# A change to a kernel

A Trainium2 kernel in raw Bass. Each change is traced through the code before it is run; then its result is given, and at the end why.

## The inputs

From the reference program:

~~~python
D_MODEL = 1024
BATCH = 1
SEQ = 256
DEPTH = 2
N_HEADS = 16
HEAD_DIM = D_MODEL // N_HEADS
N_MIXERS = 2
GRID_W = 64
NA_ROWS = 8
NA_COLS = 16
DIL_GROUPS = ((128, 1), (512, 4), (2048, 16))
N_GROUPS = len(DIL_GROUPS)
BAND_BLOCK = 128
D_FF = -(-8 * D_MODEL // (3 * 256)) * 256
RMS_EPS = 1e-6
NEG_INF = -1e30
N_A_LAYERS = (DEPTH + 1) // 2
N_B_LAYERS = DEPTH // 2
D_MIX = D_MODEL
GROUP_W = D_MIX // 4
HEAD_DIM_2 = 64
GLA_HEADS = GROUP_W // HEAD_DIM_2
GLA_GATE_RANK = 16
GLA_GATE_NORMALIZER = 16.0
GLA_CHUNK = 64
FOX_HEADS = GROUP_W // HEAD_DIM_2
FOX_BLOCK = 128
SSM_HEADS = GROUP_W // HEAD_DIM_2
SSM_HEAD_DIM = HEAD_DIM_2
SSM_GROUPS = 2
SSM_STATE = 128
SSM_CONV = 4
SSM_CHUNK = 128
SSM_XBC = GROUP_W + 2 * SSM_GROUPS * SSM_STATE
SC_GROUPS = 4
SC_CONV = 3
D_FF_2 = 2816
EPS = 1e-6
GLA_COLS = 4 * GROUP_W + GLA_GATE_RANK
FOX_COLS = 3 * GROUP_W + FOX_HEADS
SSM_COLS = GROUP_W + SSM_XBC + SSM_HEADS
SC_COLS = 3 * GROUP_W
_drawn_inputs = setup_inputs
def setup_inputs(seed=0):
    out = dict(first_inputs(seed))
    for name, value in second_inputs(seed + 1).items():
        if name != "x":
            out[name + "_2"] = value
    return out
def setup_inputs(seed=0):
    import zlib
    import numpy as np
    out = dict(_drawn_inputs(seed))
    spreads = {}
    factors = {'norm_ffn_post': 2.782,
     'ffn1_norm_2': 8.0,
     'mix_norm_2': 3.292,
     'gla_b_gate_2': 6.726,
     'gla_norm_2': 28.487,
     'fox_b_forget_2': 14.021,
     'fox_q_norm_2': 8.0,
     'fox_k_norm_2': 8.0,
     'fox_out_norm_2': 53.327,
     'ssm_conv_b_2': 19.191,
     'ssm_D_2': 26.72,
     'ssm_norm_2': 54.885,
     'sc_out_norm_2': 57.078,
     'ffn2_norm_2': 8.0}
    for name, (base, spread) in spreads.items():
        noise = np.random.default_rng([zlib.crc32(name.encode()), seed]).standard_normal(out[name].shape)
        drawn = base * np.exp(spread * noise) if base else spread * noise
        out[name] = jnp.asarray(drawn.astype(out[name].dtype))
    for name, factor in factors.items():
        out[name] = (out[name] * factor).astype(out[name].dtype)
    return out
~~~

## The kernel

This version passes the check below. Parts that the changes do not touch are left out, as marked.

~~~python
from contextlib import ExitStack
import numpy as np
from concourse import mybir
F32 = mybir.dt.float32
FR = mybir.dt.float32r
U32 = mybir.dt.uint32
ALU = mybir.AluOpType
ACT = mybir.ActivationFunctionType
AX = mybir.AxisListType
D = 1024
S = 256
FF = 2816
NF = FF // 128
NK = 8
NH = 16
RAW = 3
RING = 4
PW = 2048
NEG = -1e30
# ... lines 20 to 91 left out
class Signal:
# ... lines 93 to 96 left out
        self.at = {}
        self.known = False
    def up(self, *names):
        self.n += self.by
        for name in names:
            self.at[name if isinstance(name, tuple) else (name,)] = self.n
        return self.sem, self.by
    def of(self, *name):
        return self.sem, self.at[name] if self.known else 1
class Line:
    def __init__(self, on):
        self.on = on
        self.passed = {}
    def wait_ge(self, sem, n):
        if self.passed.get(sem.name, 0) < n:
            self.passed[sem.name] = n
            self.on.wait_ge(sem, n)
# ... lines 114 to 120 left out
         ("mix_norm_2", 0), ("ffn2_norm_2", 0), ("ffn1_norm_2", 1), ("mix_norm_2", 1), ("ffn2_norm_2", 1)]
BASE = [0, 16, 49, 89, 122, 155, 174, 207, 240, 259, 292]
# ... lines 123 to 128 stand in the diff
    with ctx:
        def sb(name, shape, dt=F32, align=32):
            return ctx.enter_context(nc.sbuf_tensor(name, shape, dt, align_bytes=align))
        def signal(name, by=1):
            return Signal(ctx.enter_context(nc.semaphore(name)), by)
# ... lines 134 to 142 left out
        xs = sb("xs", [128, 2, D], F32, 1024)
        xx = sb("xx", [128, NK, 2, S], FR)
        xh, xl = xx[:, :, 0, :], xx[:, :, 1, :]
        raw = [sb(f"raw{i}", [128, PW]) for i in range(RAW)]
        wh = [sb(f"wh{i}", [128, PW], FR) for i in range(RING)]
        wl = [sb(f"wl{i}", [128, PW], FR) for i in range(RING)]
        def arena(specs):
            c = ExitStack()
            made = {}
            with c:
                for name, shape, dt in specs:
                    made[name] = c.enter_context(nc.sbuf_tensor(name, shape, dt))
            return made
# ... lines 156 to 165 stand in the diff
                    ("drb", [128, S], F32)])
        AD["doh"], AD["dol"] = AD["dxp"][:, 0, :, :], AD["dxp"][:, 1, :, :]
        AD["dgb"] = AD["dD"][:, :, :].rearrange("p a b -> p (a b)")
        AD["dtmp"] = AD["dB"][:, 0:2, :]
        AD["dsj"] = AD["dq"][:, 0:4, :].rearrange("p (a b) c -> p a (b c)", a=2)
        AF = arena([("fhh", [128, NF, S], FR), ("fhl", [128, NF, S], FR),
                    ("fs", [128, 2, S], F32), ("ft", [128, 2, S], F32), ("fg", [128, 2, 512], F32), ("fh", [128, 3, S], F32),
                    ("fgb", [128, D], F32), ("ftm", [128, 2, D], F32), ("fsj", [128, 2, D], F32),
                    ("fth", [128, 2, 512], F32)])
        AH = arena([("hce", [128, 6, S], F32), ("hqa", [128, 2, S], F32), ("hg3", [128, 512], F32),
                    ("hg4", [128, 512], F32)] + att_of("h") +
# ... lines 177 to 186 left out
        H = AH
        cvf = H["hcv"][:, :, :].rearrange("p a b -> p (a b)")
        Xs, LS = H["hxn"][:, 0, 512:1024], H["hxn"][:, 1, :]
# ... lines 190 to 192 left out
        fo = H["hxn"][:, 0, 0:512].rearrange("p (a b) -> p a b", a=2)
        NL, NFR = H["hSS"][:, 0, :].rearrange("p (t n) -> p t n", t=2), H["hSS"][:, 1, :]
        P = [ctx.enter_context(nc.psum_tensor(f"P{i}", [128, 512], F32)) for i in range(8)]
        s_raw = [signal(f"s_raw{i}", 16) for i in range(RAW)]
# ... lines 197 to 202 stand in the diff
        mm, tx, ta, th = (signal(n) for n in ("pe_proj", "pe_turn", "pe_att", "pe_mix"))
        hi, ax, aa, af, ah = (signal(n) for n in ("act_wh", "act_x", "act_att", "act_ffn", "act_mix"))
        lo, vx, va, vf, vh = (signal(n) for n in ("dve_wl", "dve_x", "dve_att", "dve_ffn", "dve_mix"))
        gx, ga, gh = (signal(n) for n in ("pool_r", "pool_bias", "pool_mix"))
# ... lines 207 to 220 left out
        ident = cst_("ident", 128)
# ... lines 222 to 224 left out
        one = cst_("one")
# ... lines 226 to 229 left out
        PL = plan()
# ... lines 231 to 233 left out
        def halfs(hf):
            return slice(hf * 512, hf * 512 + 512)
        def toks(t):
            return slice(t * 128, t * 128 + 128)
        def far(ap):
# ... lines 239 to 244 stand in the diff
            return (7, 0, 1)[n % 3]
        def obank(f):
            return 7 if f == 7 else 6
        def dbanks(s):
            return (0, 1, 4, 5) if s == 0 else (0, 7, 4, 5)
        def fbanks(s, j):
# ... lines 251 to 257 stand in the diff
               0: (H["fg3"][:, :, :], H["fg4"][:, :, :]), 6: (xx[:, 6, :, :], xx[:, 7, :, :])}
        YOP = {c: tuple(flat(v) for v in vs) for c, vs in YOP.items()}
        NPA, NTA = ([AN[n + str(h)] for h in range(2)] for n in ("npA", "ntA"))
        DPA, DTA = ([AD[n + str(h)] for h in range(2)] for n in ("dpA", "dtA"))
        def sp_program(e):
            q = Line(e)
            def fetch(m):
                if m >= RAW:
                    q.wait_ge(*hi.of(m - RAW))
                    q.wait_ge(*lo.of(m - RAW))
                w = width(m)
                q.on.dma_start(raw[m % RAW][:, 0:w], w_all[m, :, 0:w]).then_inc(*s_raw[m % RAW].up(m))
            def gain_row(s, gb):
                if s:
                    q.wait_ge(*mm.of("half", s - 1, 1, 1))
                    q.wait_ge(*vx.of("lo", s, 1, 7))
                    q.wait_ge(*ax.of("sq", s, 1, 1))
                q.on.dma_start(gb, post[POST[s]:POST[s] + 1, :].broadcast_to([128, D])).then_inc(*s_post.up(s))
# ... lines 276 to 282 stand in the diff
            for m in range(RAW, len(PL)):
# ... lines 284 to 293 stand in the diff
                    q.wait_ge(*mm.of("half", 1, 1, 1))
                    q.wait_ge(*vx.of("lo", 2, 1, 7))
                    q.wait_ge(*ax.of("sq", 2, 1, 1))
                    q.on.dma_start(AD["dgb"][:, 0:768], dist).then_inc(*s_dist.up(0))
                if m == BASE[2] + 37:
                    q.wait_ge(*ga.of(NH - 1))
                    gain_row(2, AD["dgb"])
# ... lines 301 to 303 left out
            for h in range(2):
                for t in range(2):
                    q.wait_ge(*vx.of("x", 9, h, t))
                    q.on.dma_start(out[0, toks(t), halfs(h)], xs[:, t, halfs(h)]).then_inc(*s_out[t][h].up(0))
            for h in range(2):
                for t in range(2):
                    q.wait_ge(*s_out[t][h].of(0))
            q.wait_ge(*s_gu.of(0))
        def pe_program(e):
# ... lines 313 to 317 left out
            def mul(o, l, r, start, stop):
                return t_.on.matmul(o, l, r, start=start, stop=stop, skip_group_check=True)
            def turn(s, t, q):
                b = xbank(s, t, q)
# ... lines 322 to 328 stand in the diff
                claim(b)
                t_.wait_ge(*gx.of("r", s))
                for t in range(2):
                    k = mul(P[b][:, toks(t)], rr_[:, t:t + 1].broadcast_to([128, 128]), ident, True, True)
                k.then_inc(*tx.up(("rb", s)))
                held[b] = [(vx, "rb", s)]
            def feat(s, m, b, c0=0, c1=8, between=None):
# ... lines 336 to 341 left out
                for j in range(n):
                    o = P[b][:, j * S:(j + 1) * S]
                    for c in range(c0, c1):
                        for t in range(2):
                            t_.wait_ge(*ax.of("hi", s, t, c))
# ... lines 347 to 357 left out
            def beside(s, m, banks, c0=0, c1=8, low_first=False):
                h4 = wh[m % RING][:, :].rearrange("p (j c n) -> p j c n", j=2, c=NK)
                l4 = wl[m % RING][:, :].rearrange("p (j c n) -> p j c n", j=2, c=NK)
                def high(j, start, end):
# ... lines 362 to 365 left out
                    for c in range(c0, c1):
                        for t in range(2):
                            t_.wait_ge(*ax.of("hi", s, t, c))
# ... lines 369 to 386 left out
            def couple(s, m, banks, sig, names, between=None):
                h4 = wh[m % RING][:, :].rearrange("p (j c n) -> p j c n", j=2, c=NK)
                l4 = wl[m % RING][:, :].rearrange("p (j c n) -> p j c n", j=2, c=NK)
                for j, b in enumerate(banks):
                    claim(b)
                    t_.wait_ge(*hi.of(m))
                    for c in range(NK):
                        for t in range(2):
                            t_.wait_ge(*ax.of("hi", s, t, c))
# ... lines 396 to 421 left out
            def block(s, m, i, c, t, banks, names=(), perm=False):
# ... lines 423 to 429 left out
                else:
                    t_.wait_ge(*ax.of("hi", s, t, c))
# ... lines 432 to 559 left out
                     lambda c: (af.of("hh", s, c), vf.of("hl", s, c)), (2, 3, 4, 5), 2 if s in POST else 1, after)
            def scores_na(p):
# ... lines 562 to 571 stand in the diff
            def probs(s, n, pA, banks, place):
                for h in range(2):
                    b = banks[h]
                    claim(b)
                    t_.wait_ge(*va.of("n", s, n, h))
                    for c in range(len(place)):
                        k = t_.on.transpose(P[b][:, toks(place[c])], pA[h][:, toks(c)], ident)
                    k.then_inc(*ta.up(("t", s, n, h)))
                    held[b] = [(aa, "c", s, n, h)]
# ... lines 581 to 596 stand in the diff
                if t == 1 and i == 15:
                    turn(s + 1, 0, 1)
            def opnd_att(s):
                oh, ol = (AN["noh"], AN["nol"]) if s == 0 else (AD["doh"], AD["dol"])
                return lambda c: (oh[:, c, :], ol[:, c, :])
            def warm(b, n):
                for i in range(n):
                    t_.on.transpose(P[b][:, 0:128], ident, ident)
            def values_start(banks):
                def high(m, i, t):
                    c = 2 * m + i
                    t_.wait_ge(*ax.of("hi", 0, t, c))
# ... lines 609 to 693 left out
            def values_dil(n):
                f, t = n // 2, n % 2
                b = 6
                V_ = AD["dV"]
# ... lines 698 to 766 left out
            def hybrid(s):
# ... lines 768 to 877 left out
                def probs(f):
                    for i, b in enumerate(((3, 4), (2, 3))[f]):
                        h = 2 * f + i
                        claim(b)
                        t_.wait_ge(*ah.of("e", s, h))
                        for c in range(3):
                            k = t_.on.transpose(P[b][:, toks(c)], H["hpA" + str(i)][:, toks(c)], ident)
                        k.then_inc(*th.up(("t", s, h)))
                        held[b] = [(vh if i else ah, "c", s, h)]
# ... lines 887 to 1019 left out
            t_.wait_ge(*s_ident.of(0))
# ... lines 1021 to 1028 left out
        def act_program(e):
            a = Line(e)
            step = {"at": 0}
            def high(m):
                w, r, k = width(m), m % RAW, m % RING
                a.wait_ge(*s_raw[r].of(m))
# ... lines 1035 to 1039 left out
                a.on.activation(o, i, ACT.Copy).then_inc(*hi.up((m,)))
            def first_high(i):
                a.wait_ge(*(s_raw[0] if i else s_first).of(0))
                for hf in range(2):
                    n = slice(i * 1024 + hf * 512, i * 1024 + hf * 512 + 512)
                    a.on.activation(wh[0][:, n], raw[0][:, n], ACT.Copy).then_inc(*hi.up((0, i, hf), (0,)))
# ... lines 1046 to 1050 left out
            def enter(s):
                a.wait_ge(*mm.of("half", s - 1, 1, 1))
                a.wait_ge(*vx.of("lo", s, 1, 7))
                for h in range(2):
                    for t in range(2):
                        a.wait_ge(*ax.of("sq", s, h, t))
            def turn(s, t, q):
# ... lines 1058 to 1060 left out
                for j in range(4):
                    c = 4 * q + j
                    a.on.activation(xh[:, c, toks(t)], P[b][:, toks(j)], ACT.Identity, bias=0.0,
# ... lines 1064 to 1070 stand in the diff
                a.on.activation(dst, src, ACT.Ln).then_inc(*sig.up(name + ("ln",)))
                a.wait_ge(*sig.of(*name, "ln"))
                a.on.activation(dst, dst, ACT.Exp, bias=0.0, scale=-0.5).then_inc(*sig.up(name))
            def all_squares(s):
# ... lines 1075 to 1077 left out
                root(rr_[:, :], nw[:, 0, 0:2], ax, gx.of("v", s), "root", s)
# ... lines 1079 to 1085 left out
            def post_squares(s, h, t, banks):
                a.wait_ge(*mm.of("half", s, h, t))
                a.on.activation(SQJ[s + 1][:, t, halfs(h)], P[banks[2 * h + t]][:, :], ACT.Square, bias=0.0,
                                scale=rr_[:, t:t + 1] if s in FFNS else 1.0,
                                accum_out=ss[:, 8 + 2 * h + t:9 + 2 * h + t]).then_inc(*ax.up(("psq", s, h, t)))
# ... lines 1091 to 1134 left out
            def ffn(s):
# ... lines 1136 to 1144 left out
                def aside(j, z):
# ... lines 1146 to 1148 left out
                    a.on.activation(AF["ft"][:, z, :], P[fbanks(s, j)[z]][:, S:2 * S],
                                    ACT.Copy).then_inc(*af.up(("side", s, j, z)))
                for j in range(j0, NF):
# ... lines 1152 to 1163 left out
                    a.on.activation(AF["fhh"][:, j, :], fh[:, j % 3, :], ACT.Copy).then_inc(*af.up(("hh", s, j)))
# ... lines 1165 to 1184 left out
            def turned_probs(s, i, tA, bank, w):
# ... lines 1186 to 1188 left out
                a.on.activation(tA[:, 0:w], P[bank][:, 0:w], ACT.Copy).then_inc(*ah.up(("c", s, i)))
            def exps(s, n, pA, sm, rows, scale):
                for h in range(2):
                    a.wait_ge(*va.of("m", s, n, h))
                    if n >= 2:
                        a.wait_ge(*va.of("n", s, n - 2, h))
                    q = n % 2 * 2 + h
                    for z, (c0, w) in enumerate(rows):
                        k = a.on.activation(pA[h][:, c0:c0 + w], pA[h][:, c0:c0 + w], ACT.Exp, bias=sm[:, q, 2 + z:3 + z],
                                            scale=scale, accum_out=sm[:, q, 4 + z:5 + z])
                    k.then_inc(*aa.up(("e", s, n, h)))
            def both_probs(s, n, tA, banks, w=512):
                for h in range(2):
                    a.wait_ge(*ta.of("t", s, n, h))
                    if n:
                        a.wait_ge(*ta.of("o", s, n - 1))
# ... lines 1205 to 1211 stand in the diff
                    a.wait_ge(*ta.of("s", 0, f - 4))
                a.on.activation(AN["nq"][:, f % 4, j * S:(j + 1) * S], P[qbank(2 * f + j)][:, S:2 * S],
                                ACT.Copy).then_inc(*aa.up(("side", 0, f, j)))
            def side_dil(f, z, j):
# ... lines 1216 to 1218 left out
                o = AD["dq"][:, (f % 2) * 3 + z, j * S:(j + 1) * S]
# ... lines 1220 to 1222 left out
                a.on.activation(o, i, ACT.Copy).then_inc(*aa.up(("side", 2, f, z, j)))
            def out_dil(f):
# ... lines 1225 to 1233 stand in the diff
                exps(2, n, DPA, AD["dsmA"], ((0, 384),), 0.125)
            def drain(s, m, attend):
# ... lines 1236 to 1240 left out
            def na():
# ... lines 1242 to 1249 left out
                all_squares(0)
                ahead(5)
# ... lines 1252 to 1258 stand in the diff
                    if f >= 2:
                        probs_na(f - 2)
# ... lines 1261 to 1277 left out
            def dil():
                b0 = BASE[2]
                a.wait_ge(*s_cst.of(0))
                ahead(b0 + 5)
                enter(2)
                for z in range(3):
# ... lines 1284 to 1292 left out
                    for i in (range(2, 4) if z else range(4)):
# ... lines 1294 to 1302 left out
                        k.then_inc(*aa.up(("V", 2, z, i)))
# ... lines 1304 to 1333 left out
            def hybrid(s):
# ... lines 1335 to 1346 left out
                def flush(c):
# ... lines 1348 to 1352 left out
                    for j in range(2):
                        n = a.on.activation(YOP[c][0][:, j * S:(j + 1) * S], P[b][:, j * S:(j + 1) * S], ACT.Identity,
                                            bias=0.0, scale=par(names[c], l, j))
                    n.then_inc(*ah.up(("yh", s, c)))
                def side(dst, m, banks, z):
                    for j, b in enumerate(banks):
                        a.wait_ge(*mm.of("part", m, j))
                        a.on.activation(dst[:, j, :], P[b][:, S:2 * S], ACT.Copy).then_inc(*ah.up(("side", s, z, j)))
                def probs(h):
                    k = str(h % 2)
                    exp(s, h, H["hpA" + k], H["hsmA"], ((0, 128), (128, 256)), 1.0)
# ... lines 1364 to 1403 left out
                a.on.activation(Xs[:, :], P[1][:, :], ACT.Copy).then_inc(*ah.up(("xs", s)))
                a.wait_ge(*th.of("bt", s))
                a.on.activation(Bt_[:, :], P[2][:, 0:256], ACT.Copy).then_inc(*ah.up(("bt", s)))
                root(sm[:, 80:96], nw[:, 2, 0:16], ah, gh.of("v", s, "qk"), "root", s, "qk")
                a.wait_ge(*vh.of("nacs", s))
                a.on.activation(eac, nacs, ACT.Exp, bias=0.0, scale=-1.0).then_inc(*ah.up(("eac", s)))
# ... lines 1410 to 1412 left out
                a.on.activation(NFR, P[3][:, 0:256], ACT.Copy).then_inc(*ah.up(("nF", s)))
                ahead(m + 9)
                a.wait_ge(*vh.of("lsum", s, 0))
                a.on.activation(LS[:, halfs(0)], LS[:, halfs(0)], ACT.Exp).then_inc(*ah.up(("ls", s, 0)))
                a.wait_ge(*th.of("gu", s))
                for f in range(2):
                    n = a.on.activation(g1[:, f * S:(f + 1) * S], P[1][:, f * S:(f + 1) * S], ACT.Identity,
                                        bias=par("gla_b_gate_2", l, f), scale=1.0)
                n.then_inc(*ah.up(("g1", s)))
                a.wait_ge(*vh.of("lsum", s, 1))
                a.on.activation(LS[:, halfs(1)], LS[:, halfs(1)], ACT.Exp).then_inc(*ah.up(("ls", s, 1)))
# ... lines 1424 to 1426 left out
                a.on.activation(ST[:, :], P[4][:, 0:256], ACT.Copy).then_inc(*ah.up(("st", s)))
                a.wait_ge(*ah.of("g2a", s))
                a.on.activation(g2[:, :], g2[:, :], ACT.Exp, bias=0.0, scale=-1.0).then_inc(*ah.up(("g2e", s)))
                a.wait_ge(*ah.of("g2e", s))
                a.on.activation(g2[:, :], g2[:, :], ACT.Ln, bias=one, scale=1.0).then_inc(*ah.up(("g2l", s)))
# ... lines 1432 to 1438 left out
                a.on.activation(g3[:, :], g2[:, :], ACT.Exp, bias=0.0, scale=1.0 / 16).then_inc(*ah.up(("e3", s)))
                a.on.activation(g4[:, :], g2[:, :], ACT.Exp, bias=0.0, scale=-1.0 / 16).then_inc(*ah.up(("e4", s)))
# ... lines 1441 to 1443 left out
                a.on.activation(g5[:, :], g5[:, :], ACT.Exp, bias=0.0, scale=1.0 / 16).then_inc(*ah.up(("e5", s)))
# ... lines 1445 to 1453 left out
                a.on.activation(g1[:, :], P[1][:, :], ACT.Copy).then_inc(*ah.up(("ket", s)))
                ahead(m + 12)
                a.wait_ge(*vh.of("o", s, 3))
                a.on.activation(c2, flat(fo), ACT.Square).then_inc(*ah.up(("osq", s)))
# ... lines 1458 to 1471 left out
                for f in range(2):
                    for hb in range(2):
                        p0, c0 = 64 * hb, f * 128 + 64 * hb
# ... lines 1475 to 1479 left out
                a.on.activation(Xd[:, :], Xs[:, :], ACT.Square).then_inc(*ah.up(("ysq", s)))
# ... lines 1481 to 1486 left out
                a.on.activation(g2[:, :], P[6][:, :], ACT.Square).then_inc(*ah.up(("gsq", s)))
# ... lines 1488 to 1495 left out
                a.on.activation(Xd[:, :], c2, ACT.Square).then_inc(*ah.up(("sq", s)))
                ahead(m + 18)
                a.wait_ge(*th.of("blk", s))
                a.on.activation(Xd[:, :], P[7][:, :], ACT.Ln, bias=eps, scale=1.0).then_inc(*ah.up(("ln", s)))
                a.wait_ge(*ah.of("ln", s))
                a.on.activation(Xd[:, :], Xd[:, :], ACT.Exp, bias=0.0, scale=-0.5).then_inc(*ah.up(("sr", s)))
                a.wait_ge(*vh.of("scn", s))
                a.wait_ge(*mm.of("piece", m + 14))
                a.on.activation(YOP[6][0], c2, ACT.Copy).then_inc(*ah.up(("yh", s, 6)))
                ahead(m + 19)
# ... lines 1506 to 1512 stand in the diff
            na()
# ... lines 1514 to 1520 left out
        def dve_program(e):
            v = Line(e)
            step = {"at": 0}
            def low(m):
# ... lines 1525 to 1532 left out
                v.on.tensor_tensor(o, i, h.bitcast(F32), ALU.subtract).then_inc(*lo.up(m))
            def half_low(m, hf):
# ... lines 1535 to 1538 left out
                v.on.tensor_tensor(wl[k][:, n], raw[m % RAW][:, n], wh[k][:, n].bitcast(F32),
                                   ALU.subtract).then_inc(*lo.up((m, hf), (m,)))
                step["at"] = m + 1
            def first_low(i):
                for hf in range(2):
                    n = slice(i * 1024 + hf * 512, i * 1024 + hf * 512 + 512)
                    v.wait_ge(*hi.of(0, i, hf))
                    v.on.tensor_tensor(wl[0][:, n], raw[0][:, n], wh[0][:, n].bitcast(F32),
                                       ALU.subtract).then_inc(*lo.up((0, i, hf), (0,)))
# ... lines 1548 to 1552 left out
            def enter(s):
                v.wait_ge(*mm.of("half", s - 1, 1, 1))
                v.wait_ge(*ax.of("sq", s, 1, 1))
            def turn(s, t, q):
                b = xbank(s, t, q)
                name, l = GAINS[s]
                v.wait_ge(*ax.of("hi", s, t, 4 * q + 3))
                for j in range(4):
                    c = 4 * q + j
                    v.on.scalar_tensor_tensor(xl[:, c, toks(t)], P[b][:, toks(j)], par(name, l, c),
                                              xh[:, c, toks(t)].bitcast(F32), ALU.mult,
                                              ALU.subtract).then_inc(*vx.up(("lo", s, t, c)))
# ... lines 1565 to 1588 left out
            def gained(s, hf, t, gb, tmp, banks):
                v.wait_ge(*s_post.of(s))
                v.wait_ge(*ax.of("psq", s, hf, t))
# ... lines 1592 to 1597 left out
            def post_first(s, t, gb, tmp, banks):
                v.wait_ge(*ax.of("psq", s, 0, t))
# ... lines 1600 to 1602 left out
            def post_tile(s, t, gb, tmp, banks):
                vv, qq, dst = nw[:, 1, t:t + 1], nw[:, 1, 16 + t:17 + t], ss[:, 14 + t:15 + t]
                v.wait_ge(*ax.of("psq", s, 1, t))
                v.wait_ge(*vx.of("pre", s, t))
                v.on.scalar_tensor_tensor(vv, ss[:, 10 + t:11 + t], 1.0 / D, ss[:, 12 + t:13 + t], ALU.mult,
                                          ALU.add).then_inc(*vx.up(("pv", s, t)))
                gained(s, 1, t, gb, tmp, banks)
                v.wait_ge(*ax.of("proot", s, t))
                v.on.tensor_tensor(qq, dst, dst, ALU.mult).then_inc(*vx.up(("pq", s, t)))
                v.wait_ge(*vx.of("pq", s, t))
                v.on.scalar_tensor_tensor(qq, qq, -0.5, vv, ALU.mult, ALU.mult).then_inc(*vx.up(("pq2", s, t)))
# ... lines 1614 to 1619 stand in the diff
                                              ALU.add).then_inc(*vx.up(("x", s, q, t)))
            def post_end(s, gb, tmp, banks):
# ... lines 1622 to 1656 left out
            def ffn(s):
# ... lines 1658 to 1665 left out
                def rest(j):
                    v.wait_ge(*af.of("hh", s, j))
                    v.on.tensor_tensor(AF["fhl"][:, j, :], fh[:, j % 3, :], AF["fhh"][:, j, :].bitcast(F32),
                                       ALU.subtract).then_inc(*vf.up(("hl", s, j)))
# ... lines 1670 to 1740 left out
            def both_scores(s, n, pA, sm, rows, bias, scale):
                v.wait_ge(*ta.of("s", s, n))
                nr = len(rows)
                for h in range(2):
                    if n:
                        v.wait_ge(*ta.of("t", s, n - 1, h))
                    q = n % 2 * 2 + h
                    for z, (c0, w) in enumerate(rows):
                        k = v.on.tensor_tensor_reduce(pA[h][:, c0:c0 + w], P[2 + h][:, c0:c0 + w], bias(h, z), 1.0, -3e38,
                                                      ALU.add, ALU.max, sm[:, q, z:z + 1])
                    k.then_inc(*va.up(("r", s, n, h)))
                    v.wait_ge(*va.of("r", s, n, h))
                    v.on.tensor_scalar(sm[:, q, 2:2 + nr], sm[:, q, 0:nr], -scale, None, ALU.mult).then_inc(*va.up(("m", s, n, h)))
            def shares(s, n, pA, sm, rows):
                nr = len(rows)
                for h in range(2):
                    q = n % 2 * 2 + h
                    v.wait_ge(*aa.of("e", s, n, h))
                    v.on.reciprocal(sm[:, q, 6:6 + nr], sm[:, q, 4:4 + nr]).then_inc(*va.up(("d", s, n, h)))
                    v.wait_ge(*va.of("d", s, n, h))
                    for z, (c0, w) in enumerate(rows):
                        k = v.on.tensor_scalar(pA[h][:, c0:c0 + w], pA[h][:, c0:c0 + w], sm[:, q, 6 + z:7 + z], None, ALU.mult)
                    k.then_inc(*va.up(("n", s, n, h)))
# ... lines 1764 to 1774 stand in the diff
                            lambda h, z: AD["dB"][:, n // 2 % 2 * 2 + h, n % 2 * 384:n % 2 * 384 + 384], 0.125)
            def shares_dil(n):
# ... lines 1777 to 1784 stand in the diff
                                   ALU.subtract).then_inc(*vx.up(("ol", 2, f)))
            def drain(s, m, attend, gb, tmp):
# ... lines 1787 to 1793 left out
            def na():
# ... lines 1795 to 1807 left out
                def part(f, j):
                    o = AN["nq"][:, f % 4, j * S:(j + 1) * S]
                    v.wait_ge(*aa.of("side", 0, f, j))
# ... lines 1811 to 1838 left out
                drain(0, 12, attend, AN["ngb"], AN["ntm"])
            def dil():
                b0 = BASE[2]
                v.wait_ge(*s_cst.of(0))
# ... lines 1843 to 1847 left out
                v.on.tensor_copy(near(AD["drb"][:, :]), far(rb[:, :])).then_inc(*vx.up(("rbp", 2)))
                v.wait_ge(*tx.of("rr", 2))
                v.on.tensor_copy(rp_[:, :], P[0][:, 0:2]).then_inc(*vx.up(("rr", 2)))
                def evict(z, banks):
                    v.wait_ge(*mm.of("piece", b0 + 4 * z + 3))
                    v.wait_ge(*vx.of("rr", 2))
                    for hf in range(2):
# ... lines 1855 to 1858 left out
                        k.then_inc(*va.up(("V", 2, z, hf)))
# ... lines 1860 to 1863 left out
                def part(f, z, j):
                    o = AD["dq"][:, (f % 2) * 3 + z, j * S:(j + 1) * S]
                    i, r = P[qbank(2 * (3 * f + z) + j)][:, 0:S], rb[:, :]
                    v.wait_ge(*aa.of("side", 2, f, z, j))
# ... lines 1868 to 1909 left out
            def hybrid(s):
# ... lines 1911 to 1937 left out
                def probs(h):
                    rows = ((0, 128), (128, 256))
                    scores(s, h, (1, 7, 0, 5)[h], H["hpA0" if h % 2 == 0 else "hpA1"], hp, rows,
                           [FM[:, c0:c0 + w] for c0, w in rows], 1.0)
# ... lines 1942 to 1952 left out
                def state(c):
# ... lines 1954 to 1957 left out
                    for f in range(2):
                        for hb in range(2):
                            p0, c0 = 64 * hb, f * 128 + 64 * hb
# ... lines 1961 to 2051 left out
                v.on.scalar_tensor_tensor(g1[:, :], g1[:, :], 0.0, g2[:, :], ALU.min, ALU.subtract).then_inc(*vh.up(("ga", s)))
# ... lines 2053 to 2152 left out
            v.wait_ge(*s_ident.of(0))
            v.wait_ge(*s_prm.of(0))
# ... lines 2155 to 2162 left out
        def pool_program(e):
            g = Line(e)
            def root(dst, slot, w, src, n, sig, ready, vname, rname, act):
                vv, qq = nw[:, slot, 0:w], nw[:, slot, 16:16 + w]
                g.wait_ge(*ready)
                g.on.tensor_scalar(vv, src, 1.0 / n, EPS, ALU.mult, ALU.add).then_inc(*sig.up(vname))
# ... lines 2169 to 2176 left out
            def means(s):
                for h in range(2):
                    for t in range(2):
                        g.wait_ge(*ax.of("sq", s, h, t))
# ... lines 2181 to 2188 left out
            def dil():
                g.wait_ge(*s_cst.of(0))
                means(2)
                enter(2)
                for c in range(NK):
                    for t in range(2):
                        g.wait_ge(*ax.of("hi", 2, t, c))
# ... lines 2196 to 2199 left out
                g.wait_ge(*s_dist.of(0))
                for h in range(NH):
# ... lines 2202 to 2204 left out
                    g.on.tensor_scalar(AD["dB"][:, h % 4, 0:768], AD["dgb"][:, 0:768], float(np.float32(-8.0 * slope)), None,
                                       ALU.mult).then_inc(*ga.up(h))
# ... lines 2207 to 2251 left out
                     ah.of("root", s, "gla"))
            g.on.dma_start(gu[:, :, :], w_gu.rearrange("l k n -> k l n")).then_inc(*s_gu.up(0))
# ... lines 2254 to 2259 stand in the diff
            for s in (4, 7):
# ... lines 2261 to 2267 stand in the diff
        for s in signals:
            s.n = 0
# ... lines 2270 to 2316 left out
def packed(inputs):
# ... lines 2318 to 2346 left out
    for l in range(2):
        for name in ("norm_mix_pre", "norm_ffn_pre", "ffn1_norm_2", "mix_norm_2", "ffn2_norm_2", "gla_b_gate_2",
                     "gla_norm_2", "fox_out_norm_2", "ssm_norm_2", "sc_out_norm_2", "ssm_conv_b_2"):
            put(name, l, inputs[name][l].reshape(-1, 128).T)
        for name in ("fox_q_norm_2", "fox_k_norm_2"):
            put(name, l, np.tile(inputs[name][l], 2)[:, None])
        for name in ("ssm_conv_w_2", "sc_conv_w_2"):
            put(name, l, inputs[name][l].reshape(-1, 128).T)
        both = np.concatenate([inputs["fox_b_forget_2"][l], inputs["ssm_dt_bias_2"][l]])
# ... lines 2356 to 2368 stand in the diff
def laid_out(inputs):
    inputs = {k: np.asarray(v) for k, v in inputs.items()}
    w_all, prm, post, rpb = packed(inputs)
    cst, dist = constants()
    arrays = dict(w_all=w_all, x_in=inputs["x"], w_gu=inputs["gla_w_gate_up_2"], cst=cst, dist=dist, prm=prm,
                  post=post, rpb=rpb)
    return {k: np.ascontiguousarray(v) for k, v in arrays.items()}
# ... lines 2376 to 2388 left out
~~~

## The check

Each version is built for the chip and then run in the instruction-level simulator with its race detector on. The run must end, and the outputs must be finite and agree with the reference within bounds. A version can fail by a data race, a semaphore race, a deadlock, NaN or inf, wrong values, a read of memory that it has not written, or a refusal by the build. The simulator fills memory that was never written with NaN and refuses most reads of bytes that still belong to an earlier tile.

## Change 1, to the kernel above

~~~diff
--- before.py
+++ after.py
@@ -123,6 +123,7 @@
 TOK_FIRST = (1, 3, 4)
 BORDER = {1: (9, 11), 2: (4, 5), 3: (9, 11), 4: (9, 11)}
 SILU = "silu_and_others"
+SEGMENTS = [[(0, 0, 128)], [(32, 32, 96), (128, 0, 32)], [(128, 0, 96), (96, 96, 32)], [(128, 0, 128)]]
 YBANK = {2: 4, 4: 2, 0: 3}
 def build(nc, w_all, x_in, w_gu, cst, dist, prm, post, rpb, out):
     ctx = ExitStack()
@@ -156,10 +157,11 @@
         att = [("pA0", [128, 512], F32), ("pA1", [128, 512], F32), ("tA0", [128, 512], F32), ("tA1", [128, 512], F32)]
         def att_of(tag):
             return [(tag + n, s, d) for n, s, d in att]
-        AN = arena(att_of("n") + [("nV", [128, 2, D], F32), ("nq", [128, 4, 512], F32),
-                                  ("nB", [128, NH * 384], F32), ("nrb", [128, 2, S], F32),
+        AN = arena(att_of("n") + [("nV", [128, 4, D], F32), ("nq", [128, 4, 512], F32),
+                                  ("nB", [128, NH * 256], F32), ("nrb", [128, 2, S], F32),
                                   ("ngb", [128, D], F32), ("ntm", [128, 2, D], F32), ("noh", [128, NK, S], FR),
                                   ("nol", [128, NK, S], FR), ("nsmA", [128, 4, 8], F32)])
+        nx = AN["ntm"]
         AD = arena([("dxp", [128, 2, NK, S], FR)] + att_of("d") +
                    [("dV", [128, 3, 2, D], F32), ("dq", [128, 6, 512], F32),
                     ("dD", [128, 2, 512], F32), ("dB", [128, 4, 1024], F32), ("dsmA", [128, 4, 8], F32),
@@ -197,6 +199,7 @@
         s_first = signal("s_first", 16)
         s_x = [[signal(f"s_x0{h}", 16) for h in range(2)], [signal("s_x1", 16)]]
         s_ident, s_prm, s_cst, s_gu, s_dist = (signal(n, 16) for n in ("s_ident", "s_prm", "s_cst", "s_gu", "s_dist"))
+        s_res = signal("s_res", 16)
         s_rpb = [signal(f"s_rpb{i}", 16) for i in range(4)]
         s_post = signal("s_post", 16)
         s_out = [[signal(f"s_out{t}{h}", 16) for h in range(2)] for t in range(2)]
@@ -239,6 +242,12 @@
             return ap.rearrange("p (j a t) -> p t a j", a=2, t=2)
         def near(ap):
             return ap.rearrange("p (t a j) -> p t a j", a=2, t=2)
+        def placed(t, d):
+            return x_in[0, :, d].rearrange("(r c) d -> c r d", r=4)[32 * t:32 * t + 32, :, :]
+        def natural(ap):
+            return ap.rearrange("p (r c) -> p r c", r=4)
+        def columns(ap):
+            return ap.rearrange("p (c r) -> p r c", r=4)
         def xbank(s, t, q):
             return 6 * (1 - t) + q if s == 0 else (6, 3)[q] if s == 3 else 6 + (q if s <= 4 else t)
         def qbank(n):
@@ -251,7 +260,7 @@
             if s == 7:
                 return ((0, 2), (1, 3), (7, 6), (4, 5))[j % 4] if j < NF - 1 else (1, 0)
             return (((7, 3), (5, 6), (0, 1), (2, 4)) if s in TOK_FIRST else ((0, 3), (1, 4), (7, 6), (2, 5)))[j % 4]
-        SQJ = {0: AN["ntm"], 1: AN["nV"], 2: AF["fsj"], 3: AD["dsj"], 5: AF["fsj"], 6: H["hxn"], 8: AF["fsj"],
+        SQJ = {0: AN["nV"][:, 1:3, :], 1: AN["nV"][:, 0:2, :], 2: AF["fsj"], 3: AD["dsj"], 5: AF["fsj"], 6: H["hxn"], 8: AF["fsj"],
                9: H["hxn"]}
         SQJ[4] = SQJ[7] = AF["fsj"]
         YOP = {4: (H["fce"][:, 0:2, :], H["fce"][:, 2:4, :]), 2: (H["fce"][:, 4:6, :], H["fqa"][:, :, :]),
@@ -276,7 +285,7 @@
             q.on.dma_start(C[:, 0:128], cst[:, 0:128]).then_inc(*s_ident.up(0))
             q.on.dma_start(PR[:, :], prm).then_inc(*s_prm.up(0))
             q.on.dma_start(raw[0][:, 0:1024], w_all[0, :, 0:1024]).then_inc(*s_first.up(0))
-            q.on.dma_start(xs[:, 1, :], x_in[0, toks(1), :]).then_inc(*s_x[1][0].up(0))
+            q.on.dma_start(nx[:, 1, :], placed(1, slice(0, D))).then_inc(*s_x[1][0].up(0))
             q.on.dma_start(raw[0][:, 1024:], w_all[0, :, 1024:]).then_inc(*s_raw[0].up(0))
             for m in range(1, RAW):
                 fetch(m)
@@ -284,10 +293,12 @@
                 fetch(m)
                 if RAW <= m < RAW + 4:
                     i = m - RAW
-                    n = slice(i * 4 * 384, (i + 1) * 4 * 384)
+                    n = slice(i * 4 * 256, (i + 1) * 4 * 256)
                     q.on.dma_start(AN["nB"][:, n], rpb[:, n]).then_inc(*s_rpb[i].up(0))
                 if m == RAW + 6:
                     q.on.dma_start(C[:, 128:], cst[:, 128:]).then_inc(*s_cst.up(0))
+                if m == RAW + 7:
+                    q.on.dma_start(xs[:, :, :], x_in[0].rearrange("(t p) d -> p t d", t=2)).then_inc(*s_res.up(0))
                 if m == BASE[0] + 13:
                     gain_row(0, AN["ngb"][:, :])
                 if m == BASE[2] + 5:
@@ -322,7 +333,7 @@
                 claim(b)
                 t_.wait_ge(*(s_x[t][q * (1 - t)].of(0) if s == 0 else vx.of("x", s - 1, q, t)))
                 for j in range(4):
-                    k = t_.on.transpose(P[b][:, toks(j)], xs[:, t, (4 * q + j) * 128:(4 * q + j + 1) * 128], ident)
+                    k = t_.on.transpose(P[b][:, toks(j)], (xs if s else nx)[:, t, (4 * q + j) * 128:(4 * q + j + 1) * 128], ident)
                 k.then_inc(*tx.up(("turn", s, t, q)))
                 held[b] = [(vx, "lo", s, t, 4 * q + 3)]
             def factors(s, b=6):
@@ -562,10 +573,14 @@
                 t_.wait_ge(*va.of("q", 0, p))
                 for h in range(2):
                     claim(2 + h)
-                for t in range(2):
-                    for h in range(2):
-                        q = AN["nq"][64 * h:64 * h + 64, p % 4, :]
-                        k = mul(P[2 + h][:, t * S:(t + 1) * S], q[:, toks(t)], q[:, S:2 * S], True, True)
+                for b in range(4):
+                    o = 64 * (b % 2)
+                    for key, at, w in SEGMENTS[b]:
+                        for h in range(2):
+                            q = AN["nq"][64 * h:64 * h + 64, p % 4, :]
+                            at_ = b // 2 * 128 + at
+                            k = mul(P[2 + h][o:o + 64, at_:at_ + w], q[:, 64 * b:64 * b + 64], q[:, S + key:S + key + w],
+                                    True, True)
                 k.then_inc(*ta.up(("s", 0, p)))
                 for h in range(2):
                     held[2 + h] = [(va, "r", 0, p, h)]
@@ -581,16 +596,18 @@
             def values_na(p):
                 b = obank(p)
                 claim(b)
-                t_.wait_ge(*aa.of("V", 0, 3))
-                for y in range(2):
+                t_.wait_ge(*aa.of("V", 0, p // 4))
+                t_.wait_ge(*aa.of("V", 0, 2 + p // 4))
+                t_.wait_ge(*ga.of("V", p // 4))
+                for y in range(4):
                     for h in range(2):
                         t_.wait_ge(*aa.of("c", 0, p, h))
-                        k = mul(P[b][64 * h:64 * h + 64, 0:S], AN["nV"][:, y, (2 * p + h) * 64:(2 * p + h) * 64 + 64],
-                                NTA[h][:, y * S:(y + 1) * S], y == 0, y == 1)
+                        k = mul(P[b][64 * h:64 * h + 64, 64 * y:64 * y + 64],
+                                AN["nV"][:, y, (2 * p + h) * 64:(2 * p + h) * 64 + 64], NTA[h][:, 64 * y:64 * y + 64], True, True)
                 k.then_inc(*ta.up(("o", 0, p)))
                 held[b] = [(vx, "ol", 0, p)]
             def probs_na(p):
-                probs(0, p, NPA, (4, 5) if p < 7 else (2, 3), (0, 2, 1, 3))
+                probs(0, p, NPA, (4, 5) if p < 7 else (2, 3), (0, 1))
             def output_border(s, i, t):
                 if t == 1 and i == 13:
                     turn(s + 1, 0, 0)
@@ -1064,7 +1081,7 @@
                                     scale=par(name, l, c)).then_inc(*ax.up(("hi", s, t, c)))
             def squares(s, h, t):
                 a.wait_ge(*(s_x[t][h * (1 - t)].of(0) if s == 0 else vx.of("x", s - 1, h, t)))
-                a.on.activation(SQJ[s][:, t, halfs(h)], xs[:, t, halfs(h)], ACT.Square, bias=0.0, scale=1.0,
+                a.on.activation(SQJ[s][:, t, halfs(h)], (xs if s else nx)[:, t, halfs(h)], ACT.Square, bias=0.0, scale=1.0,
                                 accum_out=ss[:, 2 * h + t:2 * h + t + 1]).then_inc(*ax.up(("sq", s, h, t)))
             def root(dst, src, sig, ready, *name):
                 a.wait_ge(*ready)
@@ -1205,7 +1222,7 @@
                     a.on.activation(tA[h][:, 0:w], P[banks[h]][:, 0:w], ACT.Copy).then_inc(*aa.up(("c", s, n, h)))
             def out_na(p):
                 a.wait_ge(*ta.of("o", 0, p))
-                a.on.activation(AN["noh"][:, p, :], P[obank(p)][:, 0:S], ACT.Copy).then_inc(*ax.up(("oh", 0, p)))
+                a.on.activation(natural(AN["noh"][:, p, :]), columns(P[obank(p)][:, 0:S]), ACT.Copy).then_inc(*ax.up(("oh", 0, p)))
             def side_na(f, j):
                 a.wait_ge(*mm.of("part", 4 + f, j))
                 if f >= 4:
@@ -1225,9 +1242,9 @@
                 a.wait_ge(*ta.of("o", 2, 2 * f + 1))
                 a.on.activation(far(AD["doh"][:, f, :]), near(P[6][:, 0:S]), ACT.Copy).then_inc(*ax.up(("oh", 2, f)))
             def probs_na(p):
-                both_probs(0, p, NTA, (4, 5) if p < 7 else (2, 3))
+                both_probs(0, p, NTA, (4, 5) if p < 7 else (2, 3), 256)
             def exps_na(p):
-                exps(0, p, NPA, AN["nsmA"], ((0, 256), (256, 256)), 1.0)
+                exps(0, p, NPA, AN["nsmA"], ((0, 128), (128, 128)), 1.0)
             def probs_dil(n):
                 both_probs(2, n, DTA, (4, 5) if n < 15 else (2, 3), 384)
             def exps_dil(n):
@@ -1252,7 +1269,7 @@
                 a.wait_ge(*gx.of("r", 0))
                 a.wait_ge(*mm.of("piece", 3))
                 for i in range(4):
-                    a.on.activation(AN["nV"][:, i // 2, halfs(i % 2)], P[2 + i][:, :], ACT.Identity, bias=0.0,
+                    a.on.activation(AN["nV"][:, i // 2 * 3, halfs(i % 2)], P[2 + i][:, :], ACT.Identity, bias=0.0,
                                     scale=rr_[:, i // 2:i // 2 + 1]).then_inc(*aa.up(("V", 0, i)))
                 for f in range(8):
                     side_na(f, 0)
@@ -1506,7 +1523,7 @@
                 add_half(s)
                 add_end(s)
             for h in range(2):
-                a.on.dma_start(xs[:, 0, halfs(h)], x_in[0, toks(0), halfs(h)]).then_inc(*s_x[0][h].up(0))
+                a.on.dma_start(nx[:, 0, halfs(h)], placed(0, halfs(h))).then_inc(*s_x[0][h].up(0))
             a.on.preload_act_table_set(LNEXP)
             a.wait_ge(*s_ident.of(0))
             a.wait_ge(*s_prm.of(0))
@@ -1614,6 +1631,8 @@
                 v.wait_ge(*vx.of("pq2", s, t))
                 v.on.scalar_tensor_tensor(dst, qq, 1.5, dst, ALU.add, ALU.mult).then_inc(*vx.up(("pr", s, t)))
                 v.wait_ge(*vx.of("pr", s, t))
+                if s == 0:
+                    v.wait_ge(*s_res.of(0))
                 for q in range(2):
                     v.wait_ge(*vx.of("free", s, q, t))
                     v.on.scalar_tensor_tensor(xs[:, t, halfs(q)], tmp[:, t, halfs(q)], dst, xs[:, t, halfs(q)], ALU.mult,
@@ -1764,11 +1783,11 @@
             def scores_na(p):
                 v.wait_ge(*s_rpb[p // 2].of(0))
                 def bias(h, z):
-                    at = (2 * p + h) * 384 + 128 - 128 * z
-                    return AN["nB"][:, at:at + 256]
-                both_scores(0, p, NPA, AN["nsmA"], ((0, 256), (256, 256)), bias, 1.0)
+                    at = (2 * p + h) * 256 + 128 * z
+                    return AN["nB"][:, at:at + 128]
+                both_scores(0, p, NPA, AN["nsmA"], ((0, 128), (128, 128)), bias, 1.0)
             def shares_na(p):
-                shares(0, p, NPA, AN["nsmA"], ((0, 256), (256, 256)))
+                shares(0, p, NPA, AN["nsmA"], ((0, 128), (128, 128)))
             def scores_dil(n):
                 v.wait_ge(*ga.of(n // 2 * 2 + 1))
                 both_scores(2, n, DPA, AD["dsmA"], ((0, 384),),
@@ -1777,8 +1796,8 @@
                 shares(2, n, DPA, AD["dsmA"], ((0, 384),))
             def out_na(p):
                 v.wait_ge(*ax.of("oh", 0, p))
-                v.on.tensor_tensor(AN["nol"][:, p, :], P[obank(p)][:, 0:S], AN["noh"][:, p, :].bitcast(F32),
-                                   ALU.subtract).then_inc(*vx.up(("ol", 0, p)))
+                v.on.tensor_tensor(natural(AN["nol"][:, p, :]), columns(P[obank(p)][:, 0:S]),
+                                   natural(AN["noh"][:, p, :].bitcast(F32)), ALU.subtract).then_inc(*vx.up(("ol", 0, p)))
             def out_dil(f):
                 v.wait_ge(*ax.of("oh", 2, f))
                 v.on.tensor_tensor(far(AD["dol"][:, f, :]), near(P[6][:, 0:S]), far(AD["doh"][:, f, :].bitcast(F32)),
@@ -2254,6 +2273,15 @@
             g.wait_ge(*s_ident.of(0))
             g.wait_ge(*s_prm.of(0))
             means(0)
+            for hf in range(2):
+                g.wait_ge(*aa.of("V", 0, hf))
+                g.wait_ge(*aa.of("V", 0, 2 + hf))
+                V_ = AN["nV"][:, :, halfs(hf)]
+                for p0, p1, src in ((0, 32, 3), (32, 64, 0), (64, 128, 0)):
+                    g.on.tensor_copy(V_[p0:p1, 1, :], V_[p0:p1, src, :])
+                for p0, p1, src in ((0, 64, 3), (64, 96, 3), (96, 128, 0)):
+                    k = g.on.tensor_copy(V_[p0:p1, 2, :], V_[p0:p1, src, :])
+                k.then_inc(*ga.up(("V", hf)))
             means(1)
             dil()
             means(3)
@@ -2261,7 +2289,7 @@
                 means(s)
                 hybrid(s + 1)
                 means(s + 2)
-        signals = s_raw + [s_first] + s_x[0] + s_x[1] + [s_ident, s_prm, s_cst, s_gu, s_dist] + s_rpb + [s_post] + s_out[0] + s_out[1]
+        signals = s_raw + [s_first] + s_x[0] + s_x[1] + [s_ident, s_prm, s_cst, s_gu, s_dist] + s_rpb + [s_res, s_post] + s_out[0] + s_out[1]
         signals += [mm, tx, ta, th, hi, ax, aa, af, ah, lo, vx, va, vf, vh, gx, ga, gh]
         for program in (sp_program, act_program, dve_program, pool_program, pe_program):
             program(Still())
@@ -2356,13 +2384,13 @@
         put("bias8", l, np.tile(both, (128, 1)))
         for name in ("ssm_A_log_2", "ssm_D_2"):
             put(name, l, np.tile(inputs[name][l], (128, 1)))
-    rpb = np.full((2, 64, NH, 6, 64), NEG, np.float32)
-    for i in range(2):
-        for q in range(64):
-            a = min(max(q - 8, 0), 48)
-            b = a + 16
-            rpb[i, q, :, :, a:b] = inputs["na_rpb"][0][:, 5 - i:11 - i, a - q + 15:b - q + 15]
-    rpb = rpb.reshape(128, NH * 384)
+    rpb = np.full((128, NH, 2, 128), NEG, np.float32)
+    for n in range(256):
+        q, i = divmod(n, 4)
+        a = min(max(q - 8, 0), 48)
+        for k in range(4 * a, 4 * a + 64):
+            rpb[n % 128, :, n // 128, k % 128] = inputs["na_rpb"][0][:, k % 4 - i + 7, k // 4 - q + 15]
+    rpb = rpb.reshape(128, NH * 256)
     post = np.stack([inputs["norm_mix_post"][0], inputs["norm_ffn_post"][0], inputs["norm_mix_post"][1],
                      inputs["norm_ffn_post"][1]])
     return w_all, prm, post, rpb
~~~

### Trace

1. The hunks, in order.
- `SEGMENTS`: four query blocks, each a list of (key, at, width).
- Arena AN: `nV` becomes [128, 4, D], `nB` shrinks to NH*256 columns, `nx` aliases `ntm`.
- New DMA semaphore `s_res`, also added to `signals`.
- Helpers `placed`, `natural`, `columns`.
- `SQJ[0]` becomes `nV[:, 1:3]`, `SQJ[1]` becomes `nV[:, 0:2]`.
- SP: tile 1 of x goes to `nx`; `rpb` slices of 1024 columns; `xs` loaded at m = 10 on `s_res`.
- PE: `turn` reads `nx` at s = 0; `scores_na` writes 64-partition blocks of P2, P3; `values_na` does four single matmuls per head and waits on `ga` "V"; `probs_na` transposes two chunks.
- ACT: `squares` reads `nx`; `out_na` permutes; widths 256 and 128; V lands in slots 0 and 3; tile 0 goes to `nx`.
- DVE: wait on `s_res`; new bias rows; permuted `out_na`.
- Pool: twelve copies building `nV` slots 1, 2.
- Host: new `rpb` layout.

2. Token order. `placed` views x as [c, r, d] with token r*64 + c, and takes 32 columns c. The 128 rows of 4 KiB land in the order c*4 + r, so position n = 128t + partition has q = n // 4, i = n % 4, matching `divmod(n, 4)` on the host. Byte counts agree: 32*4*1024 against 128*1024. The two patterns differ in rank; the builder's handling of that is not printed, so nothing is concluded from it. The source repeats nothing and the last dimension is contiguous.

3. Bias values. Old index: row 5 - i + j; the old slice `128 - 128*z` starts at j = 2 - 2z, so for query row 2z + i and key row kr the index is 7 + kr - (2z + i). New: `k % 4 - i + 7`, the same, range 4 to 10. Column index `k // 4 - q + 15` equals the old `a - q + 15` onward. The window is keys 4a to 4a + 63, stored at k % 128.

4. Do the segments cover each window at column k % 128?
- b = 0: q 0–15, a 0–7, keys 0–91; segment keys 0–127 at 0.
- b = 1: q 16–31, a 8–23, keys 32–155; segments 32–127 at 32, 128–159 at 0.
- b = 2: q 32–47, a 24–39, keys 96–219; segments 128–223 at 0, 96–127 at 96.
- b = 3: q 48–63, a 40–48, keys 160–255; segment 128–255 at 0.
All are covered, each block fills its 128 columns, and the rest carry NEG. Block b sits at partitions 64*(b % 2), columns b // 2 * 128, so query n is at partition n % 128, half n // 128, which is `rpb[n % 128, :, n // 128]` and `at = (2p + h)*256 + 128z`. For p = 7, h = 1, z = 1 that ends at 4096, the tile's end. `s_rpb[p // 2]` holds heads 4i to 4i + 3, including 2p, 2p + 1.

5. PSUM in `scores_na`. Every matmul has start and stop set. The Trainium skill, "PSUM — Partial Sum Buffer", states that a first matmul clears bits, not data, and that different row tiles must not write one bank together. Nothing accumulates here; row tile h = 0 writes only P2 and h = 1 only P3. Output partitions start at 0 or 64. P2 and P3 columns 0–255 are wholly written before `("s", 0, p)`, and DVE reads exactly those.

6. Probabilities. `probs` transposes `pA` chunks 0, 1 to P columns 0–255: partition is key % 128, column is query n. ACT copies 256 columns. `values_na` takes columns 64y to 64y + 63, block y, against `nV[:, y]`. Slot 0 is tile 0 and slot 3 tile 1 (`i // 2 * 3`). Slot 1 needs tile 1 on partitions 0–31 and tile 0 on 32–127: the copies give (0, 32, 3), (32, 64, 0), (64, 128, 0). Slot 2 needs tile 1 on 0–95 and tile 0 on 96–127: (0, 64, 3), (64, 96, 3), (96, 128, 0). Both agree with step 4. Output column is c*4 + r; `columns` reads it as [r, c] and `natural` writes r*64 + c, so `noh`, `nol` and the residual are in natural order.

7. V waits. Head columns (2p + h)*64 lie in half p // 4: p = 3 ends at 512, p = 4 starts there. PE waits for ACT pieces p // 4 and 2 + p // 4 (slots 0, 3) and `ga` ("V", p // 4). The removed wait ("V", 0, 3) is replaced for each half read. `ga` counts 1, 2 for V, then 3 to 18 for the bias; waits go by name.

8. Pool copies. All operands are SBUF, partition starts are 0, 32, 64, 96, and source and destination share partitions. The Trainium skill, "GPSIMD Engine Reference", warns that consecutive Pool instructions do not order the cores; no copy reads slot 1 or 2, and each core runs its queue in order, but the increment rides only on the last copy, partitions 96–127. That page says an instruction completes only when all eight cores are done and idle cores also signal, so it follows each core's earlier copies. Could the scratch squares in slots 1, 2 land after the copies? Pool runs `means(0)` first, which waits `ax.of("sq", s, h, t)` for all four. Slot 0 and 3 do not overlap `SQJ[0]`.

9. Later writes to `nV[:, 0:2]`. `post_squares(0)` waits `mm "half"`; those matmuls consume `noh`, which follows `("o", 0, p)`, which follows the `ga` "V" waits, so Pool's reads and writes are finished. Deadlock? ACT's V writes need `gx "r"` from `means(0)`, issued ahead of the copies; `means(1)` comes after them. No cycle appears.

10. `nx` reuse as `tmp`. `gained` waits `ax "psq"`, downstream of the ACT squares and, through "half", of PE's turns, the only printed readers of `nx`. The three `nx` DMAs are waited on by those readers through `s_x`. At s = 0 neither reads `xs` any more.

11. `xs`. The load at m = 10 has its own semaphore, one increment of 16. The first printed reader is the residual add in `post_tile`, behind `v.wait_ge(*s_res.of(0))`. ACT and PE read `xs` at s = 1 behind `vx "x"`, which follows that wait. `post_end` and `post_first` bodies are left out. SP reaches m = 10 on `hi`, `lo` of 7, long before the drain at 12, so the wait can be met.

12. The row factor. `rr_` comes from permuted tiles, so it is in position order. V rows use it per partition of the same tiles, consistent. The q/k scaling uses `rb` built from `rr_` by `factors`, along the free axis in the same position order as `xh`. The use of `nrb` is left out.

13. Space. `nV` gains 8192 bytes per partition and `nB` loses 16*128*4 = 8192; AN is unchanged.

14. Weighing. Indices, coverage and ordering closed on printed lines, and no fault was found. Remaining exposure lies in the rank-mismatched `placed` DMA at build and in the Pool copies. The riskiest new access is Pool writing `nV` slots 1, 2 over the squares scratch, closed by `g.wait_ge(*ax.of("sq", s, h, t))` in `means(0)`, with PE's read closed by `t_.wait_ge(*ga.of("V", p // 4))`. The version is expected to pass.

Verdict before the run: it passes the check (chance of passing: 72 in 100).

### Result

The version failed with a data race.

~~~text
RaceCondition: Serialization hazard (Pool instruction with Q7 core 0 reading SBUF partitions 32-47 then Pool instruction with Q7 core 2 reading SBUF partitions 32-47): the earlier instruction is Pool instruction #14 and engine Pool is only synchronized with Pool instructions through #12 when the current instruction issues; two Q7 cores both reading, or both writing, the same 16 SBUF partitions at the same time can corrupt data and hang the Pool engine (seen on trn2 hardware). Make the Pool engine wait for the earlier instruction's completion before it issues the current one.
Earlier instruction:
I-7593 :  PL TensorCopy out=[dt.float32@nV_set+132096:[[4096, 32], [1, 512]]] in=[dt.float32@nV_set+131072:[[4096, 32], [1, 512]]] 
Current instruction:
I-7595 :  PL TensorCopy out=[dt.float32@nV_set+2048:[[4096, 64], [1, 512]]] in=[dt.float32@nV_set+3072:[[4096, 64], [1, 512]]] 
~~~

## Trying a fix

The message pairs two Pool copies into `nV`. The earlier, I-7593 (#14), is `(32, 64, 0)` into slot 1: 131072 = 32*4096, so it starts at partition 32. The current one, I-7595, is `(0, 64, 3)` into slot 2, starting at 0. Q7 cores are counted from the operand's start, so core 0 and core 2 both serve partitions 32-47. Step 8 checked data dependence only; Pool waits for nothing after #12. The mixed starts of the added copy loops set this off. The same slip pairs `(64, 128, 0)` with `(96, 128, 0)` on 96-127, and recurs from `hf` 0 to `hf` 1. A repair must make Pool wait for each copy's completion before the next. Waiting in the loops covers all pairs and keeps the copies.

~~~diff
--- before.py
+++ after.py
@@ -2279,8 +2279,9 @@
                 V_ = AN["nV"][:, :, halfs(hf)]
                 for p0, p1, src in ((0, 32, 3), (32, 64, 0), (64, 128, 0)):
-                    g.on.tensor_copy(V_[p0:p1, 1, :], V_[p0:p1, src, :])
+                    g.on.tensor_copy(V_[p0:p1, 1, :], V_[p0:p1, src, :]).then_inc(*ga.up(("v", hf, 1, p0)))
+                    g.wait_ge(*ga.of("v", hf, 1, p0))
                 for p0, p1, src in ((0, 64, 3), (64, 96, 3), (96, 128, 0)):
-                    k = g.on.tensor_copy(V_[p0:p1, 2, :], V_[p0:p1, src, :])
-                k.then_inc(*ga.up(("V", hf)))
+                    g.on.tensor_copy(V_[p0:p1, 2, :], V_[p0:p1, src, :]).then_inc(*ga.up(("v", hf, 2, p0), ("V", hf)))
+                    g.wait_ge(*ga.of("v", hf, 2, p0))
             means(1)
             dil()
~~~

Each copy now increments `ga` and Pool waits for that count before going on, so no two copies overlap. `("V", hf)` is renamed at every slot 2 copy and ends at the last, so PE waits for 6 and 12; the bias counts become 13 to 28, still reached by name. Later increments follow Pool's own waits for the copies, so neither of PE's counts, 6 and 12, is ambiguous. The remaining risk is a later fault that the first one hid, in values or in left-out lines. Chance of passing: 82 in 100.

The patched version passed the check.

The run confirms that no Pool hazard and no hidden fault remains under the check; the patched version was not run on a chip. The waits cure the fault but add more order than needed: `(0, 32, 3)` and `(32, 64, 0)` share no partition, yet the second now waits. "A repair must make Pool wait for each copy's completion before the next" therefore asks too much: a wait is needed only between two copies in which different cores serve the same partitions, as in the message's pair. Overlap among the copies is given up. "Pool waits for nothing after #12" is false: `g.wait_ge(*aa.of("V", 0, hf))` precedes the copies, but waits for ACT.

## Why change 1 failed

The deciding rule comes from the message: two Q7 cores must not both read, or both write, the same 16 partitions at once, even where they share no byte. Before the change Pool made no copies into `nV`, and PE read its two tiles in place, so no pair with different starts arose there.

The message reports corruption and hangs on trn2. This kernel was not run on a chip.

The trace in hindsight. Step 8 went wrong. It cited the warning that consecutive Pool instructions do not order the cores, then closed with "no copy reads slot 1 or 2, and each core runs its queue in order". That tests only read-after-write on bytes. It took no account of which core serves a partition when `p0` differs.

Step 8 listed the starts "0, 32, 64, 96" for legality only and never compared the copies pair by pair, though the tuples and the lack of any `wait_ge` among the six copies were printed.

Step 14 named the Pool copies as exposure but tested the wrong pair, "Pool writing `nV` slots 1, 2 over the squares scratch". Its claim that "ordering closed on printed lines" was false for the copies among themselves. The patched version keeps all six copies and their slices; only increments and waits were added. The counts in steps 3, 4, 7 and 13 recount correctly for the version traced.

To carry over. When a raw Bass change adds Pool compute instructions on partition slices, compare the ranges that they read, and the ranges that they write, pair by pair, neighbours or not. The race detector refuses two in which different Q7 cores both read, or both write, the same 16 partitions, as overlapping ranges with different start partitions can make them do, when Pool does not wait for the earlier one's completion before it issues the later, even when they share no byte.
